# A change to a kernel

A Trainium2 kernel in raw Bass. Each change is traced through the code before it is run; then its result is given, and at the end why.

## The inputs

From the reference program:

~~~python
D_MODEL = 1024
BATCH = 1
SEQ = 256
DEPTH = 1
HEAD_DIM = 64
D_MIX = D_MODEL
GDN_HEADS = (D_MIX // 2) // HEAD_DIM
GDN_WIDTH = GDN_HEADS * HEAD_DIM
SWA_Q_HEADS = (D_MIX - GDN_WIDTH) // HEAD_DIM
SWA_KV_HEADS = 2
SWA_GROUP = SWA_Q_HEADS // SWA_KV_HEADS
SWA_WIDTH = SWA_Q_HEADS * HEAD_DIM
SWA_KV_WIDTH = SWA_KV_HEADS * HEAD_DIM
WINDOW = 128
CONV_WIDTH = 4
CHUNK = 64
D_FF = ((8 * D_MODEL // 3 + 255) // 256) * 256
PROJ_WIDTH = 4 * GDN_WIDTH + 2 * GDN_HEADS + SWA_WIDTH + 2 * SWA_KV_WIDTH
EPS = 1e-6
DEPTH_2 = 2
N_MIXERS = 2
N_HEADS = 16
HEAD_DIM_2 = D_MODEL // N_HEADS
CONV_WIDTH_2 = 3
BRANCHES = ((128, 1), (512, 4), (2048, 16))
NUM_BUCKETS = 32
MAX_DISTANCE = 2048
D_FF_2 = ((8 * D_MODEL // 3 + 255) // 256) * 256
NEG_INF = -1e30
_drawn_inputs = setup_inputs
def setup_inputs(seed=0):
    out = dict(first_inputs(seed))
    for name, value in second_inputs(seed + 1).items():
        if name != "x":
            out[name + "_2"] = value
    return out
def setup_inputs(seed=0):
    import zlib
    import numpy as np
    out = dict(_drawn_inputs(seed))
    spreads = {}
    factors = {'q_norm_w': 3.393, 'k_norm_w': 3.835, 'rel_bias_2': 3.025, 'sinks': 6.881}
    for name, (base, spread) in spreads.items():
        noise = np.random.default_rng([zlib.crc32(name.encode()), seed]).standard_normal(out[name].shape)
        drawn = base * np.exp(spread * noise) if base else spread * noise
        out[name] = __import__('jax').numpy.asarray(drawn.astype(out[name].dtype))
    for name, factor in factors.items():
        out[name] = (out[name] * factor).astype(out[name].dtype)
    return out
~~~

## The kernel

This version passes the check below. Parts that the changes do not touch are left out, as marked.

~~~python
from contextlib import ExitStack
import numpy as np
import concourse.bass as bass
from concourse import mybir
F32, F32R = mybir.dt.float32, mybir.dt.float32r
ALU, ACT, AX = mybir.AluOpType, mybir.ActivationFunctionType, mybir.AxisListType
P = 128
T = 256
TT = T // P
HALF = P // 2
D = 1024
KD = D // P
# ... lines 13 to 24 left out
W_IN, W_OUT = 0, 11
# ... lines 26 to 33 left out
MOD_AT = ((0, 8), (9, 1), (10, 1), (W_OUT, 2 + EARLY_BLOCKS), (W_OUT + 2, 2), (LOOP_W, 6 - EARLY_BLOCKS)) + tuple((FFN_BASE[0] + 3 * j + 2, 1) for j in (2, 3, 4, 5))
# ... lines 35 to 54 left out
    at, n = {}, 0
    for w in range(FFN_BASE[0]):
        n += 1
        at[w] = n
# ... lines 59 to 78 left out
    at = {w: w % 3 for w in range(FFN_BASE[0])}
# ... lines 80 to 87 left out
SLOT = slots()
FORMER = {w: max((v for v in range(w) if SLOT[v] == SLOT[w]), default=None) for w in range(N_WEIGHTS)}
CONSTS = dict(ident=P, headsel=2, ones=1, flip=P, tri=P, future=P, levels=(NEXP + 1) * P, alibi=384)
VECS = dict(c=8, norm1=8, norm2=8, mix0=8, mix1=8, ffn0=8, ffn1=8, final=8, b_ada=48, conv_w=48,
            conv_k=24, gdn_w=1, qn_w=1, kn_w=1, dt_bias=8, a_log=8, sinks=8)
def columns(spec):
    out, at = {}, 0
# ... lines 95 to 101 left out
BIG_LIST = [(n, "dve") for n in ("kb01", "kb23", "q01", "q23")] + [("eg", "act")] \
    + [(n, "dve") for n in ["v0", "v1", "kt"] + [f"{u}{gi}" for u in ("G", "kk", "qk") for gi in range(4)]
       + ["sk", "sq01", "sq23"]] + [(f"tr{gi}", "act") for gi in range(4)]
# ... lines 105 to 108 left out
class Semaphores:
    def __init__(self, new):
# ... lines 111 to 120 left out
        self.masks_loaded = new("masks_loaded")
        self.gab_loaded = new("gab_loaded")
        self.t5_loaded = new("t5_loaded")
        self.t5_stored = new("t5_stored")
        self.tables_loaded = new("tables_loaded")
# ... lines 126 to 131 stand in the diff
        self.dve_step = new("dve_step")
        self.act_step = new("act_step")
        self.hi_ready = new("hi_ready")
        self.lo_ready = new("lo_ready")
# ... lines 136 to 174 left out
        self.proj_evac = new("proj_evac")
# ... lines 176 to 220 left out
        self.o_rms = new("o_rms")
        self.o_rows = new("o_rows")
        self.o_gated = new("o_gated")
        self.o_hi_done = new("o_hi_done")
# ... lines 225 to 230 stand in the diff
        self.exp_ready = new("exp_ready")
        self.sums_inverted = new("sums_inverted")
        self.probs_ready = new("probs_ready")
        self.probs_first_ready = new("probs_first_ready")
# ... lines 235 to 238 left out
        self.pv_lo = new("pv_lo")
# ... lines 240 to 252 left out
def build(nc, stream, x_in, consts_in, vectors_in, gab_in, t5_onehot, t5_log, rel_bias, out):
    t5_scratch = nc.dram_tensor("t5_scratch", (16, 384), F32, kind="Internal")
    with ExitStack() as ctx:
# ... lines 256 to 284 left out
        sink2 = sb("sink2", [P, 8, 2])
        def normed(n):
            return [h_parts[:, at:at + KD * T].rearrange("p (k t) -> p k t", k=KD) for at in (H_SHIFT[n], H_SHIFT[n] + KD * T)]
        h_hi, h_lo = normed(0)
# ... lines 289 to 291 left out
        def vecs(name):
            a, b = V_AT[name]
            return vec[:, a:b]
# ... lines 295 to 325 left out
        flat = lambda b: b.rearrange("p a b -> p (a b)")
        mod_rows = [[inv_b[:, 1024 * i + 512 * u:1024 * i + 512 * u + 512] for u in range(2)] for i in range(2)]
        ada_raw = [flat(AT), flat(qkT), flat(X), flat(kqb[:, 0:8, :])]
        mod_accs = [None, flat(kqb[:, 0:8, :]), flat(kqb[:, 8:12, :]), None]
# ... lines 330 to 344 left out
        below_cols = flat(kqb[:, 8:12, :]).rearrange("p (g c) -> p g c", g=2)
# ... lines 346 to 368 left out
        along = flat(pT2[:, :, :])[:, 0:D]
        y_rows = flat(t5[:, :, :])[:, 0:TT * D].rearrange("p (t d) -> p t d", t=TT)
        mod_accs[3] = flat(sc2[:, :, :])[:, 0:BLOCK // 2]
        acc = ctx.enter_context(nc.psum_tensor("acc", [P, 2048], F32))
        A = [acc[:, 512 * i:512 * (i + 1)] for i in range(4)]
# ... lines 374 to 379 stand in the diff
        turn_banks = {2: Bs[2:4] + A[0:2], 3: A, 4: Bs[2:4] + Bs[0:2], 5: Bs[2:4] + A[0:2]}
        BIGB = [B[0], B[1], B[3], A[0]]
        def halves(block, l):
            if l % 2:
                return block[:, 0:HALF], block[:, HALF:P]
# ... lines 385 to 402 left out
        norm_scale = [a1[:, :], a2[:, :], vecs("mix0"), vecs("ffn0"), vecs("mix1"), vecs("ffn1"), vecs("final")]
        shift2 = mods[:, 24:32]
        gate1, gate2 = mods[:, 16:24], mods[:, 40:48]
        def pair_of(tiles, w):
            pair = tiles[SLOT[w] // 3][:, 0:2, :].rearrange("p two c -> p (two c)")
            return pair.rearrange("p (k two c) -> p k two c", k=KD, two=2)
        def pieces_of(tiles, w):
            if SLOT[w] == 2:
                return tiles[0][:, 2, :].rearrange("p (k c) -> p k c", k=KD)
            return pair_of(tiles, w)[:, :, SLOT[w] % 3, :]
# ... lines 413 to 418 left out
        def row_pieces(tiles, w, k, c):
            if SLOT[w] == 2:
                return tiles[0][:, 2, D * k + 512 * c:D * k + 512 * c + 512]
            return pieces_of(tiles, w)[:, 4 * k + 2 * c:4 * k + 2 * c + 2, :]
# ... lines 423 to 518 left out
        def _(act):
            steps = [0]
            def link(ins):
                steps[0] += 1
                ins.then_inc(s.act_step, 1)
                act.wait_ge(s.act_step, steps[0])
# ... lines 525 to 530 left out
            def hi(w):
                r = weight_load(w)
                act.wait_ge(raw_landed[r % RING], (r // RING + 1) * 16)
                if FORMER[w] is not None:
                    act.wait_ge(s.block_used, STEP[FORMER[w]])
                act.activation(high_of(w), raw_of(r), ACT.Copy).then_inc(s.hi_ready, 1)
            def squares(n):
                link(act.activation(root_tmp[:, :], ones, ACT.Sqrt))
                if n:
                    hi(FFN_BASE[0] + 1)
# ... lines 541 to 549 left out
            def row_copy(n):
                act.wait_ge(s.rstd_ready, ROWED.index(n) + 1)
                act.activation(rrow[:, :], B[3][:, 256:512], ACT.Copy).then_inc(s.row_copied, 1)
            def h_high(n, ks=range(KD)):
                for k in ks:
# ... lines 555 to 557 left out
                    else:
                        act.activation(normed(n)[0][:, k, :], nt[:, k, :], ACT.Copy).then_inc(s.h_hi_ready, 1)
            act.wait_ge(s.vectors_loaded, 16)
            act.wait_ge(s.pool_zeroed, 1)
            act.activation(c_columns[:, :, 0], vecs("c"), ACT.Silu).then_inc(s.c_act, 1)
            act.activation(c_act[:, :], vecs("c"), ACT.Silu).then_inc(s.c_act, 1)
# ... lines 564 to 566 left out
            def mod_rows_copy(half, u):
                act.wait_ge(s.ada_used, 4 * half + 2 * u + 2)
                act.activation(mod_rows[half][u], B[u][:, :], ACT.Copy).then_inc(s.rows_copied, 1)
# ... lines 570 to 572 left out
            for q in range(4):
                act.activation(high_of(0)[:, 2 * q:2 * q + 2, :], raw_of(r)[:, 2 * q:2 * q + 2, :], ACT.Copy).then_inc(s.first_hi, 1)
                if q == 1:
                    mod_rows_copy(0, 1)
            hi(1)
# ... lines 578 to 580 left out
            act.activation(gab_wh[:, :], gab_w[:, :], ACT.Copy).then_inc(s.gab_hi, 1)
# ... lines 582 to 591 left out
            for w in range(6):
                hi(w + 2)
# ... lines 594 to 598 left out
                act.activation(pad[:, :, 3:259], A[w % 4].rearrange("p (a b) -> p a b", a=2), ACT.Copy).then_inc(s.pad_ready, 1)
                if w:
                    feature(w - 1)
                if w == 0:
                    act.wait_ge(s.gab_product, 1)
                    act.activation(gabT, B[0][0:16, 0:T], ACT.Copy).then_inc(s.gab_copied, 1)
                if w == 2:
# ... lines 606 to 608 left out
                    act.activation(gt[:, 4, 0:8], vecs("a_log"), ACT.Exp).then_inc(s.gate_exp, 1)
# ... lines 610 to 612 left out
            def window_queries(w):
                act.wait_ge(s.block_used, w + 1)
                act.activation(qs[:, 2 * (w - 6):2 * (w - 6) + 2, :], two(A[w % 4]), ACT.Copy).then_inc(s.proj_evac, 1)
                act.activation(head_sq[w - 2], A[w % 4], ACT.Square).then_inc(s.head_squared, 1)
            def gates(w):
                act.wait_ge(s.block_used, w + 1)
                act.activation(zT[:, 2 * (w - 9):2 * (w - 9) + 2, :], two(A[w % 4]), ACT.Copy).then_inc(s.proj_evac, 1)
            hi(8)
# ... lines 621 to 624 left out
            hi(9)
# ... lines 626 to 628 left out
            hi(10)
            act.wait_ge(s.block_used, 9)
            act.activation(ks[:, :], A[0][:, 0:256], ACT.Copy).then_inc(s.proj_evac, 1)
            act.activation(swa_vT, A[0][:, 256:512], ACT.Copy).then_inc(s.proj_evac, 1)
# ... lines 633 to 637 left out
                act.activation(DT[:, gi, :], DT[:, gi, :], ACT.Exp).then_inc(s.d_ready, 1)
            act.wait_ge(s.head_inv, 2)
            act.activation(ss[:, 2, :], ss[:, 1, :], ACT.Sqrt).then_inc(s.head_rms, 1)
            gates(9)
            hi(11)
# ... lines 643 to 648 stand in the diff
                for hh in hhs:
                    for part, (c0, c1) in enumerate(((0, 256), (256, 384))):
                        act.activation(sc[:, hh, c0:c1], sc[:, hh, c0:c1], ACT.Exp,
                                       bias=st[:, 1, 2 * hh + part:2 * hh + part + 1],
                                       accum_out=st[:, 2, 2 * hh + part:2 * hh + part + 1]).then_inc(s.exp_ready, 1)
                if a < 2 and hhs[-1] == 3:
                    act.activation(st[:, 3, :], st[:, 3, :], ACT.Exp).then_inc(s.exp_ready, 1)
            def divide_first_block(a, sc):
                act.wait_ge(s.sums_inverted, a + 1)
                st = soft_of(a)
                for hh in range(4):
                    act.activation(sc[:, hh, 256:384], sc[:, hh, 256:384], ACT.Copy,
                                   scale=st[:, 5, 2 * hh + 1:2 * hh + 2]).then_inc(s.probs_first_ready, 1)
            def probs_copy(a, bank, pT):
                if a == 0:
                    act.wait_ge(s.row_scaled, 2)
                for hh in range(4):
                    act.wait_ge(s.ptrans_ready, 4 * a + hh + 1)
                    act.activation(pT[:, hh, :], bank[hh][:, 0:384], ACT.Copy).then_inc(s.ptrans_copied, 1)
            def pv_high(a, bank, dst):
                act.wait_ge(s.pv_ready, a + 1)
                act.activation(dst, bank.rearrange("p (a b) -> p a b", a=2), ACT.Copy).then_inc(s.pv_hi, 1)
            def compact_copy(l, p):
                act.wait_ge(s.xc_ready, 2 * (l - 1) + p + 1)
                act.activation(XC[:, p, :], B[2 + p][:, :], ACT.Copy).then_inc(s.xc_copied, 1)
            def below_copy(l, p):
                act.wait_ge(s.p_ready, 2 * (l - 1) + p + 1)
                act.activation(Pm[:, p, :], B[p][:, 0:256], ACT.Copy).then_inc(s.p_copied, 1)
            def corner_copy(p):
                act.wait_ge(s.p_ready, 2 * (NEXP - 1) + p + 1)
                act.activation(Pm6[p], B[p][HALF:P, :], ACT.Copy).then_inc(s.corner_copied, 1)
            def full_copy(n, gi, bank):
                act.wait_ge(s.xf_ready, n)
                act.activation(X[:, gi, :], bank[:, :], ACT.Copy).then_inc(s.xf_copied, 1)
            for gi in range(4):
                act.wait_ge(s.xtr_ready, gi + 1)
                act.activation(X[:, gi, :].rearrange("p (i lo hi) -> p i lo hi", lo=4, hi=32),
                               big(f"tr{gi}")[:, :].rearrange("p (i hi lo) -> p i lo hi", lo=4, hi=32), ACT.Copy).then_inc(s.x_copied, 1)
            for l in range(1, NEXP):
                for p in range(2):
                    compact_copy(l, p)
                    below_copy(l, p)
# ... lines 691 to 700 stand in the diff
                if l == 5:
                    probs_copy(0, A, pT1)
                    divide_first_block(1, sc_other)
                    pv_high(0, A[0], h_hi[:, 4:6, :])
# ... lines 705 to 710 left out
            hi(13)
            probs_copy(1, A, pT1)
            pv_high(1, A[0], h_hi[:, 6:8, :])
            act.wait_ge(s.u_ready, 1)
            act.activation(u0, B[0][:, :], ACT.Copy).then_inc(s.u_copied, 1)
            act.wait_ge(s.proj_evac, 6)
            act.activation(zT[:, :, :], zT[:, :, :], ACT.Silu).then_inc(s.gates_ready, 1)
            act.wait_ge(s.o0_ready, 1)
            for par in range(2):
                rows = slice(64 * par, 64 * par + 64)
                act.activation(oT[rows, :, 0:P], B[2 + par][rows, :].rearrange("p (a b) -> p a b", a=4), ACT.Copy).then_inc(s.o_copied, 1)
            act.wait_ge(s.vn_ready, 1)
            act.activation(vn, B[0][:, :], ACT.Copy).then_inc(s.vn_copied, 1)
            act.wait_ge(s.o1_ready, 1)
            for par in range(2):
                rows = slice(64 * par, 64 * par + 64)
                act.activation(oT[rows, :, P:T], B[par][rows, :].rearrange("p (a b) -> p a b", a=4), ACT.Copy).then_inc(s.o_copied, 1)
# ... lines 728 to 731 left out
            for i in range(2):
                act.wait_ge(s.o_gated, i + 1)
                act.activation(h_hi[:, 2 * i:2 * i + 2, :], oT[:, 2 * i:2 * i + 2, :], ACT.Copy).then_inc(s.o_hi_done, 1)
            hi(14)
            hi(15)
# ... lines 737 to 742 left out
            def hid_high(f, j):
                act.wait_ge(s.ht_ready, JF * f + j + 1)
                act.activation(hid_parts(j)[0].rearrange("p a b -> p (a b)"), B[2][:, :], ACT.Copy).then_inc(s.hid_hi_ready, 1)
            def spread(f, half):
                act.wait_ge(s.bc_ready, f + half + 1)
                act.activation(along[:, 512 * half:512 * half + 512], B[3][:, :], ACT.Copy).then_inc(s.bc_copied, 1)
# ... lines 749 to 764 left out
            def ffn(f, following):
# ... lines 766 to 771 left out
                for j in range(JF):
                    if j:
                        hi(down_block(f, j - 1))
                    if f == 0 or j:
                        hi(gate_block(f, j + 1) if j < JF - 1 else down_block(f, j))
                    if j == 0:
                        hi(gate_block(f, 1) + 1)
# ... lines 779 to 781 left out
                    if f + j == 0:
                        act.wait_ge(s.h_lo_ready, 8 * 2)
                        for i, (c, t) in enumerate(BY_FEATURES):
                            act.wait_ge(s.xt_psum, i + 1)
                            act.activation(xt[:, t, 512 * c:512 * c + 512], A[2 * c + t], ACT.Copy).then_inc(s.xt_copied, 1)
                    elif 0 < j < JF - 1:
                        hi(gate_block(f, j + 1) + 1)
                    elif j and following:
                        hi(following)
# ... lines 791 to 793 left out
                    if j == JF - 1 and following:
                        hi(following + 1)
                    if j:
                        hid_high(f, j)
                if following:
                    hi(following + 2)
            ffn(0, CONV_BASE)
            turn(2)
            for i in range(4):
                w = CONV_BASE + 3 * i
                if i == 0:
                    hi(w + 3)
                    row_copy(2)
                hi(w + 4)
                hi(w + 5)
                hi(w + 6)
                act.wait_ge(s.by_ready, i + 1)
                act.activation(o_hi[:, 2 * i:2 * i + 2, :], yb, ACT.Copy).then_inc(s.by_hi, 1)
            for w in range(FFN_BASE[1], FFN_BASE[1] + 3):
                hi(w)
# ... lines 814 to 816 left out
            for i in range(5):
                w, a = QKV_BASE + 3 * i, i + 1
                if i == 0:
                    hi(w + 3)
                    row_copy(4)
                if i < 4:
                    hi(w + 4)
                if i:
                    exps(a, sc2)
                if i == 4:
                    hi(FFN_BASE[2])
                    hi(FFN_BASE[2] + 1)
                if i < 4:
                    hi(w + 5)
                    hi(w + 6)
                    act.wait_ge(s.block_used, STEP[w + 2])
                    for t in range(TT):
                        act.activation(v2[:, i % 2, t, :], A[2][:, 256 * t:256 * t + 256], ACT.Copy, scale=rms[:, t:t + 1]).then_inc(s.v_scaled, 1)
# ... lines 835 to 837 left out
            hi(FFN_BASE[2] + 2)
# ... lines 839 to 844 left out
            def rows_copy(c):
                act.wait_ge(s.y_turned, c + 1)
                act.activation(stage[:, 4 * c:4 * c + 4, 0:P], final_bank(c, 0).rearrange("p (k c) -> p k c", k=4),
                               ACT.Copy).then_inc(s.staged_act, 1)
# ... lines 849 to 854 left out
            act.activation(lower, lower, ACT.Copy, scale=rms[:, 0:1]).then_inc(s.y_scaled, 1)
# ... lines 856 to 861 left out
        def _(dve):
            steps = [0]
            def link(ins):
                steps[0] += 1
                ins.then_inc(s.dve_step, 1)
                dve.wait_ge(s.dve_step, steps[0])
            def lo(w):
                dve.wait_ge(s.hi_ready, w)
                dve.tensor_tensor(low_of(w), raw_of(weight_load(w)), high_of(w), ALU.subtract).then_inc(s.lo_ready, 1)
            def accumulate(m):
                r = mod_load(m)
                part = max(i for i in range(4) if MOD_START[i] <= m)
                k = m - MOD_START[part]
                mod_acc = mod_accs[part]
                dve.wait_ge(raw_landed[r % RING], 16 * (r // RING + 1))
                if k:
                    dve.wait_ge(s.mod_accumulated, m - MOD_START[1])
                if part < 2:
                    new = mod_acc_first if k < FIRST_BLOCKS else mod_acc
                    old = mod_acc_first if k <= FIRST_BLOCKS else mod_acc
                    if k == 0:
                        dve.tensor_scalar(new, raw[:, r % RING, :], c_act[:, 0:1], None, ALU.mult).then_inc(s.mod_accumulated, 1)
                    else:
                        dve.scalar_tensor_tensor(out=new, in0=raw[:, r % RING, :], scalar=c_act[:, k:k + 1],
                                                 in1=old, op0=ALU.mult, op1=ALU.add).then_inc(s.mod_accumulated, 1)
                    return
                lower, upper = raw[:, r % RING, 0:BLOCK // 2], raw[:, r % RING, BLOCK // 2:]
                if k == 0:
                    link(dve.tensor_scalar(mod_acc, lower, c_act[:, 0:1], None, ALU.mult))
                else:
                    link(dve.scalar_tensor_tensor(out=mod_acc, in0=lower, scalar=c_act[:, 2 * k:2 * k + 1],
                                                  in1=mod_acc, op0=ALU.mult, op1=ALU.add))
                dve.scalar_tensor_tensor(out=mod_acc, in0=upper, scalar=c_act[:, 2 * k + 1:2 * k + 2],
                                         in1=mod_acc, op0=ALU.mult, op1=ALU.add).then_inc(s.mod_accumulated, 1)
            def modulation(part):
# ... lines 897 to 901 left out
                if part % 2 == 0:
                    link(ins)
                    ins = dve.scalar_tensor_tensor(out=a2[:, :], in0=mods[:, 32:40], scalar=1.0, in1=vecs("norm2"),
# ... lines 905 to 913 left out
            def first_low(k):
                dve.wait_ge(s.h_hi_ready, k + 1)
                dve.tensor_tensor(h_lo[:, k, :], nt[:, k, :], h_hi[:, k, :], ALU.subtract).then_inc(s.h_lo_ready, 1)
            def first_scales(half):
# ... lines 918 to 920 left out
                dve.tensor_tensor(a1[:, c], a1[:, c], vecs("norm1")[:, c], ALU.mult).then_inc(s.mod_ready, 1)
            def first_shifts(half):
                c, at = slice(4 * half, 4 * half + 4), 484 + 8 * half
                dve.wait_ge(s.rows_summed, 2 * half + 2)
                dve.tensor_tensor(mods[:, c], STAT[:, at:at + 4], vecs("b_ada")[:, c], ALU.add).then_inc(s.mod_ready, 1)
# ... lines 926 to 948 left out
                    if m == 0:
                        dve.wait_ge(s.mod_ready, 5)
                    dve.scalar_tensor_tensor(out=x[:, m, :], in0=acc[:, 256 * m:256 * m + 256], scalar=gate1[:, m:m + 1], in1=x[:, m, :],
                                             op0=ALU.mult, op1=ALU.add).then_inc(s.x_ready, 1)
# ... lines 953 to 960 stand in the diff
            for k in range(KD):
                dve.tensor_tensor(nt[:, k, :], x[:, k, :], B[3][:, 256:512], ALU.mult).then_inc(s.x_scaled, 1)
            def first_lows(quarters):
                r = weight_load(0)
# ... lines 965 to 978 left out
            lo(1)
# ... lines 980 to 988 left out
            for w in range(6):
# ... lines 990 to 994 left out
                lo(w + 2)
# ... lines 996 to 1018 left out
                if w == 1:
# ... lines 1020 to 1022 left out
                    link(dve.tensor_tensor(v8(gt[:, 6, :]), ga[:, :, 0:8],
                                           vecs("dt_bias").unsqueeze(1).broadcast_to([P, TT, 8]), ALU.add))
# ... lines 1025 to 1049 left out
            four = lambda b: b.rearrange("p (i c) -> p i c", i=4)
            lo(8)
            at = MOD_START[1]
            accumulate(at)
            at += 1
# ... lines 1055 to 1065 stand in the diff
            row_scale("kb01", kbT[:, 0:2, :], kT[:, 0:2, :])
            row_scale("kb23", kbT[:, 2:4, :], kT[:, 2:4, :])
            row_scale("q01", qT[:, 0:2, :], qT[:, 0:2, :])
            accumulate(at)
            at += 1
            lo(10)
            accumulate(at)
# ... lines 1073 to 1100 left out
            accumulate(at)
# ... lines 1102 to 1112 left out
            wait_big("sk")
            dve.wait_ge(s.proj_evac, 3)
            big_read("sk", dve.scalar_tensor_tensor(out=ks[:, :], in0=ks[:, :], scalar=vecs("kn_w"), in1=big("sk")[:, 0:256],
# ... lines 1116 to 1124 left out
            for _ in range(EARLY_BLOCKS):
                accumulate(at)
                at += 1
            lo(W_OUT)
            def softmax_max(a, bank, sc, hhs=range(4)):
                st = soft_of(a)
                for hh in hhs:
# ... lines 1132 to 1136 left out
                    else:
                        ins = dve.tensor_tensor(sc[:, hh, :], t5[:, 4 * (a - 2) + hh, :], bank[hh][:, 0:384], ALU.add)
                    ins.then_inc(s.scores_biased, 1)
                    dve.wait_ge(s.scores_biased, 4 * a + hh + 1)
                    for part, (c0, c1) in enumerate(((0, 256), (256, 384))):
# ... lines 1142 to 1148 stand in the diff
            def softmax_inverse(a):
                st = soft_of(a)
                dve.wait_ge(s.exp_ready, 8 * (a + 1) + min(a + 1, 2))
                if a < 2:
                    link(dve.tensor_tensor(st[:, 4, :], st[:, 2, :], st[:, 3, :], ALU.add))
# ... lines 1154 to 1164 left out
            def pv_low(a, bank, dst, high):
                dve.wait_ge(s.pv_hi, a + 1)
                dve.tensor_tensor(dst, bank.rearrange("p (a b) -> p a b", a=2), high, ALU.subtract).then_inc(s.pv_lo, 1)
            softmax_max(0, A, sc1, range(2))
            for l in range(1, NEXP):
# ... lines 1170 to 1187 left out
                if l == 4:
                    softmax_div(0, sc1)
                    lo(W_OUT + 1)
                if l == 5:
                    softmax_inverse(1)
                    softmax_div(1, sc_other)
# ... lines 1194 to 1206 stand in the diff
            dve.tensor_copy(S1, B[1][:, 0:256]).then_inc(s.s_copied, 1)
            accumulate(at)
            at += 1
            dve.wait_ge(s.r_ready, 1)
            v4 = lambda ap, par: ap.rearrange("p (i two e) -> p i two e", two=2, e=HD)[:, :, par, :]
# ... lines 1212 to 1214 left out
            for _ in range(OUTPUT_BLOCKS):
                accumulate(at)
# ... lines 1217 to 1220 left out
            for i in range(2):
                dve.wait_ge(s.o_rows, i + 1)
                o = oT[:, 2 * i:2 * i + 2, :]
                link(dve.scalar_tensor_tensor(out=o, in0=o, scalar=vecs("gdn_w"), in1=two(B[i]), op0=ALU.mult, op1=ALU.mult))
                dve.wait_ge(s.gates_ready, 1)
                dve.tensor_tensor(o, o, zT[:, 2 * i:2 * i + 2, :], ALU.mult).then_inc(s.o_gated, 1)
            for i in range(2):
                dve.wait_ge(s.o_hi_done, i + 1)
                dve.tensor_tensor(h_lo[:, 2 * i:2 * i + 2, :], oT[:, 2 * i:2 * i + 2, :], h_hi[:, 2 * i:2 * i + 2, :],
                                  ALU.subtract).then_inc(s.o_lo_done, 1)
            while at < MOD_START[3]:
                accumulate(at)
                at += 1
            lo(14)
            lo(15)
            modulation(1)
            lo(FFN_BASE[0] + 1)
# ... lines 1238 to 1287 left out
            def ffn(f, following):
# ... lines 1289 to 1294 left out
                for j in range(JF):
                    if j:
                        lo(down_block(f, j - 1))
                    if f == 0 and j in (2, 3, 4, 5):
                        accumulate(MOD_START[3] + j - 2)
                    if f == 0 or j:
                        lo(gate_block(f, j + 1) if j < JF - 1 else down_block(f, j))
                    if j == 0:
                        lo(gate_block(f, 1) + 1)
# ... lines 1304 to 1306 left out
                    if 0 < j < JF - 1:
                        lo(gate_block(f, j + 1) + 1)
                    elif j and following:
                        lo(following)
# ... lines 1311 to 1315 left out
                if following:
                    lo(following + 1)
# ... lines 1318 to 1320 left out
            for i in range(4):
                w = CONV_BASE + 3 * i
                if i == 0:
                    lo(w + 2)
                    lo(w + 3)
                    dve.wait_ge(s.row_copied, 1)
                    link(dve.tensor_tensor(rrow2[:, :], rrow[:, :], rrow[:, :], ALU.mult))
                lo(w + 4)
                dve.wait_ge(s.block_used, STEP[w + 1])
                link(dve.tensor_tensor(two(c_sb), two(conv_banks[i % 2][1]), both(rrow2[:, :]), ALU.mult))
                lo(w + 5)
# ... lines 1332 to 1347 left out
                lo(w + 6)
                dve.wait_ge(s.by_hi, i + 1)
                dve.tensor_tensor(o_lo[:, 2 * i:2 * i + 2, :], yb, o_hi[:, 2 * i:2 * i + 2, :], ALU.subtract).then_inc(s.by_lo, 1)
            for w in range(FFN_BASE[1], FFN_BASE[1] + 3):
                lo(w)
# ... lines 1353 to 1357 left out
            for i in range(5):
# ... lines 1359 to 1361 left out
                if i < 4:
                    if i == 0:
                        lo(w + 2)
                        lo(w + 3)
                        dve.wait_ge(s.row_copied, 2)
                        link(dve.tensor_scalar(back(rrow2[:, :], TT), rrow[:, :].rearrange("p (n c) -> p n c", n=TT), HD ** -0.5, None, ALU.mult))
                    lo(w + 4)
# ... lines 1369 to 1372 left out
                    lo(w + 5)
# ... lines 1374 to 1376 left out
                if i == 4:
                    lo(FFN_BASE[2])
                    lo(FFN_BASE[2] + 1)
                if i < 4:
                    dve.wait_ge(s.block_used, STEP[w + 1])
                    dve.tensor_tensor(k2[:, i % 2, :, :], two(A[1]), both(rrow[:, :]), ALU.mult).then_inc(s.qk_scaled, 1)
                    lo(w + 6)
                if i:
                    pv_low(a, A[3] if i < 4 else Bs[0], o_lo[:, 2 * i - 2:2 * i, :], o_hi[:, 2 * i - 2:2 * i, :])
            lo(FFN_BASE[2] + 2)
# ... lines 1387 to 1423 left out
        def _(pe):
# ... lines 1425 to 1431 left out
            def three(o, wh, wl, xh, xl, first, last):
                mm(o, wh, xh, first, False)
                mm(o, wh, xl, False, False)
                return mm(o, wl, xh, False, last)
            def column_half(w, bank, ks, after_one=None):
# ... lines 1437 to 1440 left out
                for k in ks:
# ... lines 1442 to 1448 left out
                    for mt in range(2):
                        c = slice(P * mt, P * mt + P)
                        ins = three(bank[:, 256 * mt:256 * mt + 256], wh[:, k, c], wl[:, k, c], h_hi[:, k, :], h_lo[:, k, :],
# ... lines 1452 to 1454 left out
            def column_block(w, bank, n=None, halfway=None, between=None, ahead=2):
# ... lines 1456 to 1460 left out
                for k, mt in order:
# ... lines 1462 to 1468 left out
                    ins = three(bank[:, 256 * mt:256 * mt + 256], wh[:, k, c], wl[:, k, c], h_hi[:, k, :], h_lo[:, k, :],
                                k == 0 and mt == 0, k == KD - 1)
                ins.then_inc(s.block_used, 1)
            def row_block(w, oh_, ol_, k0, first=False, n=None, tiles=range(KD)):
                pe.wait_ge(s.lo_ready, w + 1)
                wh, wl = high_of(w), low_of(w)
                for m in tiles:
                    c = slice(P * (m % 2), P * (m % 2) + P)
                    for k in range(2):
                        ins = three(acc[:, 256 * m:256 * m + 256], wh[:, 4 * k + m // 2, c], wl[:, 4 * k + m // 2, c],
                                    oh_[:, k0 + k, :], ol_[:, k0 + k, :], first and k == 0 and m % 2 == 0, False)
                    if n is not None and m % 2 and m < KD - 1:
                        ins.then_inc(s.acc_tile_done, 1)
                    if n is not None and m in (5, 6):
                        square_sums(n, 2 * m - 10)
                        square_sums(n, 2 * m - 9)
                if tiles[-1] == KD - 1:
                    ins.then_inc(s.block_used, 1)
            def token_rows(w, oh_, ol_, k0, banks, order=BY_FEATURES, first=False, r=None, halfway=None, before_last=None):
                pe.wait_ge(s.lo_ready, w + 1)
                for i, (c, t) in enumerate(order):
# ... lines 1490 to 1495 left out
                    for k in range(2):
                        oh, ol = oh_[:, k0 + k, tok], ol_[:, k0 + k, tok]
                        wh, wl = row_pieces((w_hi, w_hi2), w, k, c), row_pieces((w_lo, w_lo2), w, k, c)
                        mm(bank, oh, wh, first and k == 0, False)
# ... lines 1500 to 1572 left out
            def head_sums(src, tiles, col, width):
                for t in range(TT):
                    for i in range(tiles):
# ... lines 1576 to 1578 left out
            def wait_bank(w):
# ... lines 1580 to 1582 left out
                elif v >= 6:
                    pe.wait_ge(s.proj_evac, v - 5)
# ... lines 1585 to 1590 left out
            for w in range(6):
                project(w)
                if w == 0:
                    pe.wait_ge(s.gab_lo, 1)
                    for k in range(KD):
                        a, b = gab_wh[:, 16 * k:16 * k + 16], gab_wl[:, 16 * k:16 * k + 16]
                        ins = three(B[0][0:16, 0:T], a, b, h_hi[:, k, :], h_lo[:, k, :], k == 0, k == KD - 1)
# ... lines 1598 to 1625 left out
            def rows(name, coef, tiles, rhs=ident, tts=range(TT), width=T):
                before(name)
                for i, tile in enumerate(tiles):
# ... lines 1629 to 1690 left out
            pe.wait_ge(s.proj_evac, 4)
# ... lines 1692 to 1698 left out
            rows("sk", sat, (4,))
# ... lines 1700 to 1705 left out
                for i in range(4):
                    ins = pe.transpose(big(f"tr{gi}")[:, P * i:P * i + P], XT[:, gi, P * i:P * i + P], ident)
                ins.then_inc(s.xtr_ready, 1)
            def scores(a, bank, q, k):
# ... lines 1710 to 1716 stand in the diff
                        for hh in (2 * b, 2 * b + 1):
                            r = slice(64 * (hh % 2), 64 * (hh % 2) + 64)
                            if own:
                                mm(bank[hh][:, 0:256], q(b)[r, P:T], k(b)[r, 0:T], True, True)
                            else:
                                mm(bank[hh][:, 256:384], q(b)[r, 0:P], k(b)[r, 0:P], True, True).then_inc(s.scores_ready, 1)
            def transposes(a, bank, sc, perm):
                for hh in range(4):
                    pe.wait_ge(s.probs_ready, 4 * a + hh + 1)
# ... lines 1726 to 1732 stand in the diff
                        ins = pe.transpose(bank[hh][:, P * i:P * i + P], sc[:, hh, P * i:P * i + P], perm)
                    ins.then_inc(s.ptrans_ready, 1)
            def values(a, bank, pT, v, out=None):
                out = bank[0] if out is None else out
                if a > 2:
                    pe.wait_ge(s.pv_lo, a)
# ... lines 1739 to 1746 left out
                ins.then_inc(s.pv_ready, 1)
            swa_q = lambda a: (lambda i: qs[:, 2 * a + i, :])
            swa_k = lambda i: ks[:, :]
            swa_v = lambda t, hh: vs[:, t, 64 * (hh % 2):64 * (hh % 2) + 64]
# ... lines 1751 to 1756 stand in the diff
                    src = XT[:, 2 * p:2 * p + 2, :].rearrange("p g (i two c) -> p (g i) two c", two=2, c=P)[:, :, par, :]
                    ins = mm(B[2 + p][HALF * par:HALF * par + HALF, :].rearrange("p (q c) -> p q c", c=P),
                             second_ident[:, :], src, True, True)
                ins.then_inc(s.xc_ready, 1)
# ... lines 1761 to 1838 left out
            values(1, A, pT1, swa_v)
            pe.wait_ge(s.xt_ready, 4 + 1)
            inv_of = lambda h, t: X[:, 2 * t + h % 2, P * (h // 2):P * (h // 2) + P]
            qk_of = lambda h, t: qkT[:, 2 * t + h % 2, P * (h // 2):P * (h // 2) + P]
            for h in range(8):
# ... lines 1844 to 1851 stand in the diff
                e = slice(HD * h, HD * h + HD)
                ins = mm(B[1][r, HD * (h // 2):HD * (h // 2) + HD], kd[:, e], u0[:, e], True, True)
            ins.then_inc(s.s_ready, 1)
            pe.wait_ge(s.xt_ready, 4 + 2)
            for h in range(8):
                r = slice(64 * (h % 2), 64 * (h % 2) + 64)
                ins = mm(B[2 + h % 2][r, P * (h // 2):P * (h // 2) + P], u0[:, HD * h:HD * h + HD], qk_of(h, 0), True, True)
            ins.then_inc(s.o0_ready, 1)
            pe.wait_ge(s.s_copied, 1)
            for i in range(4):
                for par in range(2):
# ... lines 1863 to 1875 stand in the diff
                i = h // 2
                mm(B[h % 2][r, P * i:P * i + P], vn[:, HD * h:HD * h + HD], qk_of(h, 1), h < 2, False)
            for h in range(8):
                r = slice(64 * (h % 2), 64 * (h % 2) + 64)
                i = h // 2
                ins = mm(B[h % 2][r, P * i:P * i + P], S1[r, HD * i:HD * i + HD], qdT[r, i, :], False, True)
            ins.then_inc(s.o1_ready, 1)
            row_block(W_OUT + 1, h_hi, h_lo, 6, tiles=range(0, 4))
# ... lines 1884 to 1888 left out
            row_block(W_OUT + 1, h_hi, h_lo, 6, tiles=range(4, 6))
# ... lines 1890 to 1898 left out
            row_block(W_OUT + 1, h_hi, h_lo, 6, tiles=range(6, 8))
            modulation(1, range(8))
            pe.wait_ge(s.o_lo_done, 1)
            row_block(W_OUT + 2, h_hi, h_lo, 0)
            modulation(1, range(8, 16))
            pe.wait_ge(s.o_lo_done, 2)
            row_block(W_OUT + 3, h_hi, h_lo, 2, n=1, tiles=range(3))
            modulation(2, range(8))
            row_block(W_OUT + 3, h_hi, h_lo, 2, n=1, tiles=range(3, KD))
# ... lines 1908 to 1939 left out
            def spread(f, half):
# ... lines 1941 to 1944 left out
                v = gate2 if f == 0 else vecs("final")
# ... lines 1946 to 1949 left out
            def ffn(f):
# ... lines 1951 to 1960 left out
                for j in range(1, JF):
# ... lines 1962 to 1972 left out
                    token_rows(down_block(f, j - 1), *hid_parts(j - 1), 0, A, first=j == 1, halfway=lambda: turn_hid(f, j))
# ... lines 1974 to 1984 left out
            for i in range(4):
# ... lines 1986 to 1988 left out
                token_rows(CONV_OUT + i, o_hi, o_lo, 2 * i, Bs, first=i == 0, r=2 if i == 3 else None,
# ... lines 1990 to 1994 left out
            for i in range(5):
# ... lines 1996 to 1999 left out
                if i < 4:
# ... lines 2001 to 2007 left out
                    for t in range(TT):
                        tok = slice(P * t, P * t + P)
                        for k in range(KD):
                            ins = three(A[2][:, 256 * t:256 * t + 256], h_hi[:, k, tok], h_lo[:, k, tok], wh[:, k, :], wl[:, k, :],
                                        k == 0 and t == 0, k == KD - 1)
                    ins.then_inc(s.block_used, 1)
                else:
                    pe.wait_ge(s.v_scaled, TT * i)
                    token_rows(ATT_OUT, o_hi, o_lo, 0, A, first=True, before_last=lambda: pe.wait_ge(s.pv_lo, 5))
# ... lines 2017 to 2021 left out
            pe.wait_ge(s.pv_lo, 6)
# ... lines 2023 to 2069 left out
def lay_out(v):
# ... lines 2071 to 2078 left out
    pair = np.concatenate([np.concatenate([r(64) + 64 * j, r(64) + 64 * (4 + j)]) for j in range(4)])
    starts = [512, 768, 0, 256, 1024, 1280, 1536, 1792]
    w = [cols(w_in, r(a, a + 256)) for a in starts]
    w += [cols(w_in, 2064 + pair[0:256]), cols(w_in, 2064 + pair[256:512]), cols(w_in, r(2576, 2832))]
    w += [rows(w_out, 512 + pair[0:256]), rows(w_out, 512 + pair[256:512]), rows(w_out, r(256)), rows(w_out, r(256, 512))]
# ... lines 2084 to 2106 left out
        k, at = n - MOD_START[part], MOD_COLS[part]
# ... lines 2108 to 2125 left out
    put("sinks", v["sinks"][0][[2 * a + hh // 2 + 4 * (hh % 2) for a in range(2) for hh in range(4)]][None, :])
# ... lines 2127 to 2148 left out
~~~

## The check

Each version is built for the chip and then run in the instruction-level simulator with its race detector on. The run must end, and the outputs must be finite and agree with the reference within bounds. A version can fail by a data race, a semaphore race, a deadlock, NaN or inf, wrong values, a read of memory that it has not written, or a refusal by the build. The simulator fills memory that was never written with NaN and refuses most reads of bytes that still belong to an earlier tile. The race detector takes semaphore waits and drains, with what follows from them, as order. Queue order serves between TensorE's matmuls and transposes, except in the row-tile case below; on another engine it does not order a compute instruction's write after an earlier compute instruction's read, whatever the distance. It also counts as data races, when nothing orders them, two engines on one PSUM bank and 32-partition quadrant, reads included; two matmuls from different row tiles of one tiling mode into one bank and quadrant; and two Pool instructions in which different Q7 cores both read or both write the same 16 partitions, the cores being counted from each operand's start partition. A wait on an engine's compute instruction covers its earlier compute instructions. Most reads of SBUF or PSUM bytes last written under another tensor's name are refused, padding included.

## Change 1, to the kernel above

~~~diff
--- before.py
+++ after.py
@@ -126,6 +126,7 @@
         self.out_stored = new("out_stored")
         self.pool_zeroed = new("pool_zeroed")
         self.c_act = new("c_act")
+        self.sinks_doubled = new("sinks_doubled")
         self.mod_accumulated = new("mod_accumulated")
         self.mod_summed = new("mod_summed")
         self.mod_ready = new("mod_ready")
@@ -225,6 +226,7 @@
         self.o_lo_done = new("o_lo_done")
         self.v_transposed = new("v_transposed")
         self.v_ready = new("v_ready")
+        self.sinks_placed = new("sinks_placed")
         self.scores_ready = new("scores_ready")
         self.scores_biased = new("scores_biased")
         self.negmax_ready = new("negmax_ready")
@@ -374,6 +376,7 @@
         B = [ctx.enter_context(nc.psum_tensor(f"bank{i}", [P, 512], F32)) for i in range(4, 8)]
         STAT = B[2]
         mod_bank = [STAT, B[3], B[2], B[3]]
+        sink_psum = [A[1][:, 384:400], A[3][:, 384:400]]
         conv_banks = [[b[:, :] for b in B[0:3]], A[0:3]]
         Bs = [b[:, :] for b in B]
         acc_of = [None, A, Bs, A, A, A]
@@ -643,6 +646,11 @@
             act.wait_ge(s.v_transposed, 1)
             act.activation(vs[:, :, :].rearrange("p t c -> p (t c)"), A[3][:, 0:T], ACT.Copy).then_inc(s.v_ready, 1)
             gates(10)
+            act.wait_ge(s.sinks_doubled, 2)
+            act.wait_ge(s.v_ready, 1)
+            act.wait_ge(s.proj_evac, 5)
+            for pair in range(2):
+                act.activation(sink_psum[pair], flat(sink2[:, :, :]), ACT.Copy).then_inc(s.sinks_placed, 1)
             def exps(a, sc, hhs=range(4)):
                 st = soft_of(a)
                 act.wait_ge(s.negmax_ready, 2 * a + hhs[0] // 2 + 1 if a < 2 else a + 3)
@@ -691,10 +699,10 @@
                 if l == 1:
                     exps(0, sc1, range(2))
                 if l == 2:
+                    hi(12)
                     exps(0, sc1, range(2, 4))
                 if l == 3:
                     exps(1, sc_other, range(2))
-                    hi(12)
                 if l == 4:
                     divide_first_block(0, sc1)
                     exps(1, sc_other, range(2, 4))
@@ -953,8 +961,8 @@
             dve.wait_ge(s.vectors_loaded, 16)
             dve.wait_ge(s.c_act, 2)
             link(dve.tensor_scalar(qk_w[:, :], vecs("qn_w"), HD ** -0.5, None, ALU.mult))
-            link(dve.tensor_copy(sink2[:, :, 0], vecs("sinks")))
-            link(dve.tensor_copy(sink2[:, :, 1], vecs("sinks")))
+            dve.tensor_copy(sink2[:, :, 0], vecs("sinks")).then_inc(s.sinks_doubled, 1)
+            dve.tensor_copy(sink2[:, :, 1], vecs("sinks")).then_inc(s.sinks_doubled, 1)
             link(dve.tensor_scalar(b_scale[:, :], vecs("b_ada")[:, 8:16], 1.0, None, ALU.add))
             inverse_mean(0)
             dve.wait_ge(s.rstd_ready, 1)
@@ -1055,11 +1063,11 @@
             dve.wait_ge(s.head_sums, 1)
             link(dve.tensor_scalar(hs[:, 0, :], STAT[:, 64:96], EPS, None, ALU.add))
             dve.reciprocal(hs[:, 1, :], hs[:, 0, :]).then_inc(s.head_inv, 1)
-            lo(9)
             hsv = hs[:, 2, :].rearrange("p (t c) -> p t c", t=TT)
             dve.wait_ge(s.head_rms, 1)
             dve.tensor_tensor(v8(coefk[:, :]), v8(beta[:, :]), hsv[:, :, 0:8], ALU.mult).then_inc(s.coef_ready, 1)
             dve.tensor_scalar(v8(coefq[:, :]), hsv[:, :, 8:16], HD ** -0.5, None, ALU.mult).then_inc(s.coef_ready, 1)
+            lo(9)
             def row_scale(name, dst, src):
                 wait_big(name)
                 big_read(name, dve.tensor_tensor(dst, src, two(big(name)), ALU.mult))
@@ -1142,7 +1150,8 @@
                         link(dve.tensor_reduce(st[:, 0, 2 * hh + part:2 * hh + part + 1], sc[:, hh, c0:c1], AX.X, ALU.max))
                 c = slice(2 * hhs[0], 2 * hhs[-1] + 2)
                 if a < 2:
-                    sk = sink2[:, 4 * a + hhs[0]:4 * a + hhs[-1] + 1, :].rearrange("p h t -> p (h t)")
+                    dve.wait_ge(s.sinks_placed, 2)
+                    sk = sink_psum[hhs[0] // 2][:, 8 * a + 2 * hhs[0]:8 * a + 2 * hhs[-1] + 2]
                     link(dve.tensor_tensor(st[:, 0, c], st[:, 0, c], sk, ALU.max))
                     link(dve.tensor_tensor(st[:, 3, c], sk, st[:, 0, c], ALU.subtract))
                 dve.tensor_scalar(st[:, 1, c], st[:, 0, c], -1.0, None, ALU.mult).then_inc(s.negmax_ready, 1)
@@ -1194,13 +1203,13 @@
                     accumulate(at)
                     at += 1
                     pv_low(0, A[0], h_lo[:, 4:6, :], h_hi[:, 4:6, :])
+                    accumulate(at)
+                    at += 1
             for p in range(2):
                 dve.wait_ge(s.qt_ready, 2 * (NEXP - 1) + p + 1)
                 corner = X[0:HALF, 2 * p:2 * p + 2, :].rearrange("p g (i c) -> p (g i) c", c=P)[:, :, HALF:P]
                 dve.tensor_tensor(corner, corner, B[2 + p][0:HALF, :].rearrange("p (q c) -> p q c", c=HALF),
                                   ALU.subtract).then_inc(s.xt_ready, 1)
-            accumulate(at)
-            at += 1
             pv_low(1, A[0], h_lo[:, 6:8, :], h_hi[:, 6:8, :])
             lo(W_OUT + 2)
             dve.wait_ge(s.s_ready, 1)
@@ -1710,7 +1719,7 @@
                 for b in range(2):
                     for hh in (2 * b, 2 * b + 1):
                         if a == 1:
-                            pe.wait_ge(s.scores_biased, hh + 1)
+                            pe.wait_ge(s.negmax_ready, hh // 2 + 1)
                         elif a > 0:
                             pe.wait_ge(s.ptrans_copied, 4 * a - 4 + hh + 1)
                     for own in (True, False):
@@ -1726,7 +1735,7 @@
                     if a < 2:
                         pe.wait_ge(s.probs_first_ready, 4 * a + hh + 1)
                     if a == 0:
-                        pe.wait_ge(s.scores_biased, 4 + hh + 1)
+                        pe.wait_ge(s.negmax_ready, 2 + hh // 2 + 1)
                     elif a == 1 and hh == 0:
                         pe.wait_ge(s.pv_lo, 1)
                     for i in range(3):
@@ -1751,6 +1760,7 @@
             pe.wait_ge(s.big_read_dve, big_reads(BIG_INDEX["sq23"], "dve"))
             pe.wait_ge(s.v_ready, 1)
             pe.wait_ge(s.proj_evac, 6)
+            pe.wait_ge(s.sinks_placed, 2)
             scores(0, A, swa_q(0), swa_k)
             def chosen_rows(p):
                 for par in range(2):
@@ -1844,8 +1854,7 @@
                 e = slice(HD * h, HD * h + HD)
                 ins = by_halves(B[0][:, e], inv_of(h, 0), vb[:, 0, e], True, True)
             ins.then_inc(s.u_ready, 1)
-            pe.wait_ge(s.pv_lo, 2)
-            row_block(W_OUT, h_hi, h_lo, 4, first=True, tiles=range(0, 3))
+            row_block(W_OUT, h_hi, h_lo, 4, first=True, tiles=(2, 3, 4))
             pe.wait_ge(s.u_copied, 1)
             for h in range(8):
                 r = slice(64 * (h % 2), 64 * (h % 2) + 64)
@@ -1863,13 +1872,14 @@
                     r = slice(64 * par, 64 * par + 64)
                     ins = mm(B[par][:, HD * i:HD * i + HD], kbgT[r, i, :], S1[r, HD * i:HD * i + HD], True, True)
             ins.then_inc(s.r_ready, 1)
-            row_block(W_OUT, h_hi, h_lo, 4, first=True, tiles=range(3, 6))
+            pe.wait_ge(s.pv_lo, 2)
+            row_block(W_OUT, h_hi, h_lo, 4, first=True, tiles=(5, 0, 1))
             pe.wait_ge(s.r_done, 2)
             for h in range(8):
                 e = slice(HD * h, HD * h + HD)
                 ins = by_halves(B[0][:, e], inv_of(h, 1), r1[:, e], True, True)
             ins.then_inc(s.vn_ready, 1)
-            row_block(W_OUT, h_hi, h_lo, 4, first=True, tiles=range(6, 8))
+            row_block(W_OUT, h_hi, h_lo, 4, first=True, tiles=(6, 7))
             pe.wait_ge(s.vn_copied, 1)
             for h in range(8):
                 r = slice(64 * (h % 2), 64 * (h % 2) + 64)
~~~

### Trace

1. The hunks in order.
 - New semaphores `sinks_doubled` and `sinks_placed`.
 - `sink_psum`: columns 384:400 of `A[1]` and `A[3]`.
 - ACT waits `sinks_doubled` 2, `v_ready` 1, `proj_evac` 5, then makes two copies of `sink2` into `sink_psum`.
 - `hi(12)` moves from l==3 to l==2, before `exps(0, sc1, range(2, 4))`.
 - DVE: both `sink2` copies lose `link` and increment `sinks_doubled`.
 - `lo(9)` moves behind the `head_rms` wait and the two `coef_ready` writes.
 - `softmax_max` reads the sinks from PSUM.
 - One `accumulate` moves from after the corner subtraction into the loop, behind `pv_low(0)`.
 - `scores(1)` and `transposes(0)` wait on `negmax_ready` instead of `scores_biased`.
 - PE waits `sinks_placed` 2 before `scores(0)`.
 - `row_block(W_OUT)` takes tiles (2,3,4), (5,0,1), (6,7), and `pv_lo` 2 is awaited before the second group.

2. Sink copy, source side. Two DVE copies fill `sink2[:, :, 0]` and `[:, :, 1]` after `vectors_loaded`. ACT waits for 2, and only DVE increments. The next DVE instruction is a `link` on `b_scale`, which reads neither. `steps[0]` is counted inside `link`, so dropping two calls leaves the step values consistent. The flattened source is [P,16] and each destination is [P,16] fp32. The Trainium skill (PSUM) permits a 4-byte ScalarE write to PSUM, so the operand is legal.

3. Does the ACT write meet earlier users of `A[1]` or `A[3]`? Block w lands in `A[w % 4]`: block 9 in `A[1]`, block 7 in `A[3]`, followed by the v transposes in `A[3]`. The `proj_evac` increments are: w=6 1, w=7 2, ks 3, `swa_vT` 4, `gates(9)` 5, `gates(10)` 6. Waiting for 5 covers ACT's own read of `A[1]`; `v_ready` 1 covers its read of `A[3]` and the earlier `Square` there. PE's writes precede through `block_used` 10 and `v_transposed`. Block 10 goes to `A[2]`, and `BIGB` takes only `A[0]` from this set. No printed access overlaps. PE then waits `sinks_placed` 2 before `scores(0)`, which closes the bank against scores.

4. Do the sink bytes survive? Scores write 0:256 and 256:384, and transposes write 0:384. A `first_mm` clears written bits over the bank but not data, per the Trainium skill (PSUM). Columns 384:400 keep their values. `values(0)` writes `A[0]` only. Row blocks start after all softmax maxima for a=0 and 1.

5. Are the indices the same? Old slice for a=1, hhs=(2,3): heads 6:8, flattened columns 12:16. New: 8+4=12 to 8+6+2=16. For a=0, (0,1): 0:4 both ways. The bank is `hhs[0] // 2`, so (0,1) reads `A[1]` and (2,3) reads `A[3]`. Each instruction has one PSUM tensor input, the other being `st` in SBUF, which is legal.

6. Bank sharing between DVE sink reads and PE. During `scores(0)`, DVE reads `A[1]` for the first pair while PE may write `A[2]` and `A[3]`; these are different banks. The sink read follows the biasing of hh=1, which reads the bank that PE has finished. `scores(1)` for hh 0,1 waits `negmax_ready` 1, for hh 2,3 waits 2. `transposes(0)` waits 3 for hh 0,1 and 4 for hh 2,3. The `negmax_ready` increment follows both linked reads of `sk`. Every PE write to `A[1]` or `A[3]` is therefore ordered after them. Had `scores_biased` stayed, this would race; the replaced waits close it.

7. Can those waits deadlock? The `negmax_ready` increment stands in the same `softmax_max` call as the biasing and needs only DVE links plus `sinks_placed`, already met. The last hh of each pair needed that same call before. For hh=0 the new wait also needs hh=1's earlier scores, which PE issues in the preceding call; for the transposes it needs the b=0 half of `scores(1)`, also issued earlier. No cycle.

8. `hi(12)`: `FORMER[12]` is 9, so it needs `block_used` 10, long since passed before `gates(9)`. Order of `hi_ready` stays 11, 12, 13. Its load: printed DVE order has 1 accumulation before `lo(9)`, 1 before `lo(10)`, then more with the early blocks before `lo(11)`, matching `MOD_AT` entries 9, 10, W_OUT as loads ahead of that weight. Load 12 then needs ring slots released before softmax starts, unless `LOOP_W`, left out, is 12. The two accumulations before `lo(13)` match `(W_OUT + 2, 2)`, and the rest of those before the FFN fall before `lo(14)`, which points to `LOOP_W` as 14. No block is visible.

9. `lo(9)` moved: does ACT need it before `head_rms`? Before its printed `head_rms` increment, which follows `head_inv` 2, ACT does `hi(10)`, waits `block_used` 9 (block 8), copies ks, and makes the DT exps; DVE here awaits `head_rms` 1. `hi(10)` needs load 10, two places after load 9. With `RING` at least 3 its slot was last held by something consumed before `lo(9)`. `RING` and PE's position of block 9 relative to the DT products are left out. `gates(9)` stands after `head_rms`, which fits block 9 coming later on PE. This remains the least certain place.

10. Moved `accumulate`: it sits at the depth of `pv_low(0)`, which runs once, so the total count of `at` is unchanged. It waits for its predecessor through `mod_accumulated`. Its load is ahead of load 13, with load 12 already consumed by `lo(W_OUT + 1)` at l==4. The target is `mod_acc_first` or `kqb[:, 0:8, :]`; `FIRST_BLOCKS` is left out. The previous accumulation, already in the loop, is next to it, and nothing printed uses that part of `kqb` between the two places. No fault shows.

11. Row block. Even tiles set `first_mm`. Bank 1: 2 then 3. Bank 2: 4 then 5. Bank 0: 0 then 1. Bank 3: 6 then 7. No clear hits a partial sum. `tiles[-1]` is 4, 1, 7, so `block_used` increments once. Tiles 2,3,4 touch `A[1]` and `A[2]` only, last read by `probs_copy(1)`, which `values(1)` must follow to use `pT1`; its wait lines are left out. The data read is `h_hi`/`h_lo` 4:6, covered by the `pv_lo` 1 wait in `transposes(1)`.

12. `pv_lo` 2 protects bank 0, read by `pv_high(1)` and `pv_low(1)`. It is awaited before (5,0,1), and DVE runs `pv_low(1)` before its `s_ready` wait, so no cycle arises. PE's intervening writes go to B banks, guarded by `xt_ready`, `u_copied` and `s_copied`.

13. Weighing. No printed line yields a fault. The riskiest new access is DVE's sink read in `A[1]`/`A[3]`, closed by `pe.wait_ge(s.negmax_ready, ...)` in both users. Remaining doubt lies in the ring depth for `lo(9)` and `hi(12)`. The forecast is a pass.

Verdict before the run: it passes the check (chance of passing: 83 in 100).

### Result

The version passed the check. It also gave the right result on a Trainium2 chip.

## Why change 1 passed

A near version failed with a data race:

~~~text
PsumBankConflict: PSUM bank conflict (core 0): DVE READ(acc) and the earlier PE WRITE(acc) both use PSUM bank 3, partitions 0-31, and nothing orders them: the earlier instruction is PE instruction #848 and engine DVE is only synchronized with PE instructions through #844.
Prior Instruction I-4291 :  PE Matmult out=[dt.float32@acc_set+1792:[[2048, 128], [1, 128]]] in=[dt.float32@ks_set+16384:[[256, 64], [1, 128]], dt.float32@qs_set+65792:[[1024, 64], [1, 128]]] start_tensor_calc=True stop_tensor_calc=True tile_size=(64, 128) tile_position=(64, 0)  update:S[scores_ready]++1
[cut]
~~~

From that version to this one (the hunks that bear on the fault; 3 others are left out):

~~~diff
--- before.py
+++ after.py
@@ -377,5 +377,5 @@
         STAT = B[2]
         mod_bank = [STAT, B[3], B[2], B[3]]
-        sink_psum = A[3][:, 384:400]
+        sink_psum = [A[1][:, 384:400], A[3][:, 384:400]]
         conv_banks = [[b[:, :] for b in B[0:3]], A[0:3]]
         Bs = [b[:, :] for b in B]
@@ -646,7 +646,10 @@
             act.wait_ge(s.v_transposed, 1)
             act.activation(vs[:, :, :].rearrange("p t c -> p (t c)"), A[3][:, 0:T], ACT.Copy).then_inc(s.v_ready, 1)
+            gates(10)
             act.wait_ge(s.sinks_doubled, 2)
-            act.activation(sink_psum, flat(sink2[:, :, :]), ACT.Copy).then_inc(s.sinks_placed, 1)
-            gates(10)
+            act.wait_ge(s.v_ready, 1)
+            act.wait_ge(s.proj_evac, 5)
+            for pair in range(2):
+                act.activation(sink_psum[pair], flat(sink2[:, :, :]), ACT.Copy).then_inc(s.sinks_placed, 1)
             def exps(a, sc, hhs=range(4)):
                 st = soft_of(a)
@@ -1148,6 +1151,6 @@
                 c = slice(2 * hhs[0], 2 * hhs[-1] + 2)
                 if a < 2:
-                    dve.wait_ge(s.sinks_placed, 1)
-                    sk = sink_psum[:, 8 * a + 2 * hhs[0]:8 * a + 2 * hhs[-1] + 2]
+                    dve.wait_ge(s.sinks_placed, 2)
+                    sk = sink_psum[hhs[0] // 2][:, 8 * a + 2 * hhs[0]:8 * a + 2 * hhs[-1] + 2]
                     link(dve.tensor_tensor(st[:, 0, c], st[:, 0, c], sk, ALU.max))
                     link(dve.tensor_tensor(st[:, 3, c], sk, st[:, 0, c], ALU.subtract))
~~~

The place most easily broken is DVE reading the sinks in a bank that PE writes. In the near version all sinks lie in `A[3][:, 384:400]`, so the first pair's `softmax_max(0, A, sc1, range(2))` reads bank 3 while `scores(0)` is still running. The message fits exactly. PE #848 writes `acc` + 1792, which is bank 3, columns 256:384, with `qs` at partition 64, tile 1: a=0, hh=3, `own` False. It is the last of the four score matmuls for hh 2 and 3, #845 to #848, so #844, as far as DVE had synchronized, is the last score matmul of hh=1.

Here `sink_psum[hhs[0] // 2]` makes that read come from `A[1]`, whose scores are finished; the second pair reads `A[3]` only after its own scores. The rule comes from the check and the PSUM page: two engines may not be on one bank and quadrant unordered, even at disjoint columns.

The later writers are held by `negmax_ready`: `scores(1)` waits 1, then 2, and `transposes(0)` waits 3, then 4. `pe.wait_ge(s.sinks_placed, 2)` orders ACT's placement before `scores(0)`. What happens with the bank split but with `scores_biased` or without that PE wait was not run.

The trace in hindsight. The forecast was right. Step 6 decided it, with the different banks of the first pair and of the remaining `scores(0)` writes. Its sentence "Every PE write to `A[1]` or `A[3]` is therefore ordered after them" is false: the `scores(0)` writes to a pair's own bank come before that pair's sink read, and only `scores(1)`, `transposes(0)` and later writes are ordered after it. Step 13 credits only the `negmax_ready` waits, while the near run shows the bank split to be needed too. Step 8's "long since passed before `gates(9)`" is not shown: `gates(9)` itself waits for `block_used` 10, and it is because `hi(12)` stands after `gates(9)` that its wait is already met. Steps 8 and 9 guessed at `LOOP_W`, `RING` and PE's order, and steps 10 and 11 left `FIRST_BLOCKS` and the wait lines in `values` open; the pass settles these doubts for this version.

To carry over. When an operand moves into spare columns of a PSUM bank, check each read of it against every other engine's access to that whole bank and quadrant, including matmuls of the same round still running for other heads. Then move the release of the bank from the last old read to the last new one.
